# A change to a kernel

A Trainium2 kernel in raw Bass. Each change is traced through the code before it is run; then its result is given, and at the end why.

## The inputs

From the reference program:

~~~python
D_MODEL = 1024
BATCH = 1
SEQ = 512
DEPTH = 2
N_A_LAYERS = DEPTH // 2
N_B_LAYERS = DEPTH - N_A_LAYERS
N_HEADS = 8
A_HEAD_DIM = 64
A_QK_WIDTH = N_HEADS * 2 * A_HEAD_DIM
A_V_WIDTH = N_HEADS * 2 * A_HEAD_DIM
B_GROUPS = ((128, 1), (512, 4), (2048, 16))
B_NUM_GROUPS = len(B_GROUPS)
B_HEAD_DIM = 64
B_QK_WIDTH = B_NUM_GROUPS * N_HEADS * B_HEAD_DIM
B_OUT_WIDTH = N_HEADS * B_HEAD_DIM
Q_BLOCK = 128
REL_BUCKETS = 32
REL_MAX_EXACT = 16
REL_MAX_DIST = 2048
MOE_GROUPS = 4
MOE_EXPERTS_PER_GROUP = 8
MOE_EXPERTS = MOE_GROUPS * MOE_EXPERTS_PER_GROUP
MOE_TOP_K = 2
MOE_HIDDEN = 512
MOE_BLOCK = 128
EPS = 1e-6
kernel_name = 'hybrid_yoco_diffattn_dilated_hmoe'
_drawn_inputs = setup_inputs
def setup_inputs(seed: int = 0) -> dict:
    key = jax.random.key(seed)
    ks = jax.random.split(key, 28)
    D = D_MODEL
    def nrm(k, shape, scale):
        return jax.random.normal(k, shape, jnp.float32) * scale
    def gain(k, shape):
        return 1.0 + 0.02 * jax.random.normal(k, shape, jnp.float32)
    return {
        'x': nrm(ks[0], (BATCH, SEQ, D), 1.0),
        'c': nrm(ks[1], (BATCH, D), 1.0),
        'rel_bias': nrm(ks[2], (REL_BUCKETS, N_HEADS), 0.5),
        'ada_w': nrm(ks[3], (DEPTH, D, 6 * D), 0.02),
        'ada_b': nrm(ks[4], (DEPTH, 6 * D), 0.02),
        'norm_attn': gain(ks[5], (DEPTH, D)),
        'norm_ffn': gain(ks[6], (DEPTH, D)),
        'a_w_qkv': nrm(ks[7], (N_A_LAYERS, D, 2 * A_QK_WIDTH + A_V_WIDTH), D ** -0.5),
        'a_q_norm': gain(ks[8], (N_A_LAYERS, A_HEAD_DIM)),
        'a_k_norm': gain(ks[9], (N_A_LAYERS, A_HEAD_DIM)),
        'a_lambda': nrm(ks[10], (N_A_LAYERS, 4, A_HEAD_DIM), 0.1),
        'a_subln': gain(ks[11], (N_A_LAYERS, 2 * A_HEAD_DIM)),
        'a_w_o': nrm(ks[12], (N_A_LAYERS, A_V_WIDTH, D), A_V_WIDTH ** -0.5),
        'kv_norm': gain(ks[13], (D,)),
        'kv_ada_w': nrm(ks[14], (D, 2 * D), 0.02),
        'kv_ada_b': nrm(ks[15], (2 * D,), 0.02),
        'kv_w': nrm(ks[16], (D, 2 * B_QK_WIDTH), D ** -0.5),
        'kv_k_norm': gain(ks[17], (B_NUM_GROUPS, B_HEAD_DIM)),
        'b_w_q': nrm(ks[18], (N_B_LAYERS, D, B_QK_WIDTH), D ** -0.5),
        'b_q_norm': gain(ks[19], (N_B_LAYERS, B_NUM_GROUPS, B_HEAD_DIM)),
        'b_w_o': nrm(ks[20], (N_B_LAYERS, B_OUT_WIDTH, D), B_OUT_WIDTH ** -0.5),
        'moe_w_group': nrm(ks[21], (DEPTH, D, MOE_GROUPS), D ** -0.5),
        'moe_b_group': nrm(ks[22], (DEPTH, MOE_GROUPS), 0.01),
        'moe_w_expert': nrm(ks[23], (DEPTH, D, MOE_EXPERTS), D ** -0.5),
        'moe_b_expert': nrm(ks[24], (DEPTH, MOE_EXPERTS), 0.01),
        'moe_w_gate': nrm(ks[25], (DEPTH, MOE_EXPERTS, D, MOE_HIDDEN), D ** -0.5),
        'moe_w_up': nrm(ks[26], (DEPTH, MOE_EXPERTS, D, MOE_HIDDEN), D ** -0.5),
        'moe_w_down': nrm(ks[27], (DEPTH, MOE_EXPERTS, MOE_HIDDEN, D), MOE_HIDDEN ** -0.5),
    }
def setup_inputs(seed=0):
    import zlib
    import numpy as np
    out = dict(_drawn_inputs(seed))
    spreads = {}
    factors = {'norm_attn': 7.802,
     'a_q_norm': 8.0,
     'a_k_norm': 6.35,
     'a_subln': 3.907,
     'kv_norm': 8.0,
     'kv_ada_b': 6.49,
     'kv_k_norm': 8.0,
     'b_q_norm': 8.0,
     'moe_b_group': 3.868,
     'moe_b_expert': 5.536}
    for name, (base, spread) in spreads.items():
        noise = np.random.default_rng([zlib.crc32(name.encode()), seed]).standard_normal(out[name].shape)
        drawn = base * np.exp(spread * noise) if base else spread * noise
        out[name] = jnp.asarray(drawn.astype(out[name].dtype))
    for name, factor in factors.items():
        out[name] = (out[name] * factor).astype(out[name].dtype)
    return out
~~~

## The kernel

This version passes the check below. Parts that the changes do not touch are left out, as marked.

~~~python
import math
from contextlib import ExitStack
import numpy as np
import concourse.bass as bass
from concourse import mybir
F32 = mybir.dt.float32
I32 = mybir.dt.int32
ALU = mybir.AluOpType
ACT = mybir.ActivationFunctionType
AX = mybir.AxisListType
ds = bass.ds
P = 128
D = 1024
S = 512
LAYERS = 2
KC = D // P
TC = S // P
# ... lines 18 to 21 left out
NG, PER_G, E, HID = 4, 8, 32, 512
# ... lines 23 to 32 left out
C_ID, C_TRI, C_ONE = 0, 128, 256
# ... lines 34 to 42 left out
FIXED = 2
WIDE, PAIRS, FOURS = 4, 6, 4
NARROW = WIDE + 2 * PAIRS
NB = WIDE + PAIRS + FOURS
# ... lines 47 to 49 left out
def halves(p):
    return 2 if COLS[p] == 0 else 1 if COLS[p] <= WIDE else 2 if COLS[p] < WIDE + PAIRS else 4
def rank_of(p, half):
    if COLS[p] == 0:
        return half
    first = {1: FIXED + COLS[p] - 1, 2: FIXED + WIDE + 2 * (COLS[p] - WIDE - 1), 4: NARROW + 4 * (COLS[p] - WIDE - PAIRS)}
# ... lines 56 to 129 left out
def constants():
# ... lines 131 to 139 left out
    c[:, C_KEY:C_KEY + E] = (np.maximum(FIXED - np.arange(E), 0) << 18) - np.arange(E)
# ... lines 141 to 145 left out
    c[:, C_KCOL] = (np.maximum(FIXED - np.arange(P), 0) << 18) - np.arange(P)
# ... lines 147 to 156 left out
        self.eng, self.sem, self.base, self.n, self.it, self.per = eng, sem, 0, 0, 0, 0
# ... lines 158 to 168 left out
        self.sem, self.base = sem, base
    def __call__(self, value):
        return self.sem, value + self.base
def program(nc, t, const, masks, buckets, out):
    with ExitStack() as ctx:
# ... lines 174 to 185 left out
        W = sb("W", [P, 3840])
        C = sb("C", [P, C_END])
# ... lines 188 to 201 left out
        slot_gate, gatec = sb("slot_gate", [P, NB]), sb("gatec", [P, 1])
# ... lines 203 to 205 left out
        tok = sb("tok", [P, NB], I32)
        token = sb("token", [P, NB])
        eid = sb("eid", [P, E], I32)
        psum = ctx.enter_context(nc.psum_tensor("psum", [P, 8 * 512], F32))
        bank = [psum[:, 512 * i:512 * (i + 1)] for i in range(8)]
# ... lines 211 to 213 left out
        tri, ones = C[:, C_TRI:C_TRI + P], C[:, C_ONE:C_ONE + P]
# ... lines 215 to 236 left out
        counts = dict(
# ... lines 238 to 241 left out
            wo_pe=2 * TC, y_added=2 * TC, x_re_in=16, diag=2, gate_pe=2, gate_row=4,
            ss2=TC, arg2=TC, root2=TC, xn2=TC, xt2_pe=KC, ht2=KC + KC // 2 + 2, ht2_v=KC // 2 + 2, xn_out=16,
            rw_in=64, route_pe=3, route_e=2, route_e_done=2, picked=4, rank_pe=4, ranks_read=1,
            tab_f=1, tab_pe=1, tok_ready=1, eid_ready=1, flag_ready=1, g_zero=1,
# ... lines 246 to 250 left out
        t1_in, t1_pe, t1_copy = sem("t1_in"), sem("t1_pe"), sem("t1_copy")
# ... lines 252 to 299 left out
        ov_names = ["w", "g", "xr_pe", "xr_t", "gu_pe", "silu", "hid", "hid_pe", "hid_t", "dn_pe", "y", "scat", "step",
                    "tab_f", "tab_pe", "tok", "step_dve", "step_tab"]
# ... lines 302 to 344 left out
        def _(sp):
# ... lines 346 to 374 left out
            for l in range(LAYERS):
# ... lines 376 to 400 left out
                for i, (p, kind, half) in enumerate(MOE_ORDER):
                    r = rank_of(p, half)
                    if r < FIXED:
# ... lines 404 to 455 left out
        def _(pool):
# ... lines 457 to 481 left out
            for l in range(LAYERS):
# ... lines 483 to 529 left out
                pool.wait_ge(*s["tok_ready"](1))
                for p in (1, 2):
                    gather(tok[:, column(p)], p % 2, s["gath"][p % 2].sem)
                pool.wait_ge(*s["flag_ready"](1))
                for p in range(1, NB - 2):
                    b = p % 2
                    pool.wait_ge(*s["xr_pe"](p * 2 + 2))
                    gather(tok[:, column(p + 2)], b, s["gath"][b].sem)
                most = pool.value_load(flag[0:1, 0:1], min_val=0, max_val=S)
                with pool.If(most > 0):
                    main_step, step = step, Steps(pool, o["step"].sem)
# ... lines 541 to 544 left out
                    pool.wait_ge(*o["tok"](OV_ROUNDS))
# ... lines 546 to 563 left out
        def _(act):
# ... lines 565 to 585 left out
            for l in range(LAYERS):
# ... lines 587 to 612 left out
                if l == 0:
# ... lines 614 to 667 left out
                    for n in range(UNITS0 + 6):
# ... lines 669 to 694 left out
                        if n == 28:
                            act.wait_ge(*s["gate_pe"](1))
                            act.wait_ge(row_out, 16 * N_ROWS)
                            for i in range(2):
                                act.activation(by_eights(ga_row[0])[:, 4 * i:4 * i + 4, :], bank[3 + i].rearrange("p (j q) -> p j q", j=4),
                                               ACT.Identity).then_inc(s["gate_row"].sem, 1)
# ... lines 701 to 782 left out
                if l == 1:
                    act.wait_ge(*s["gate_pe"](1))
                    for i in range(2):
                        act.activation(by_eights(ga_row[1])[:, 4 * i:4 * i + 4, :], bank[6 + i].rearrange("p (j q) -> p j q", j=4),
                                       ACT.Identity).then_inc(s["gate_row"].sem, 1)
# ... lines 788 to 820 left out
                for i in range(2):
                    act.activation(by_eights(gf_row)[:, 4 * i:4 * i + 4, :], bank[5 + i].rearrange("p (j q) -> p j q", j=4),
                                   ACT.Identity).then_inc(s["gate_row"].sem, 1)
# ... lines 824 to 874 left out
        def _(dve):
# ... lines 876 to 900 left out
            for l in range(LAYERS):
# ... lines 902 to 1133 left out
                dve.wait_ge(*s["gate_row"](2))
# ... lines 1135 to 1159 left out
                OHS = W[:, 3072:3328].rearrange("p (a n) -> p a n", n=E)
                OHW = W[:, 0:2 * A * E].rearrange("p (a n) -> p a n", n=2 * E)
                EM = W[:, 528:656].rearrange("p (c n) -> p c n", c=TC)
                M3 = W[:, 656:784].rearrange("p (c n) -> p c n", c=TC)
                ranks = bank[1][:, 0:TC * E].rearrange("p (c n) -> p c n", c=TC)
                R2, OV = W[:, 3328:3456], W[:, 3456:3584]
                key, rank, base, extra = (W[:, 3584 + 32 * i:3616 + 32 * i] for i in range(4))
                wide_more, wide_base = (W[:, 784 + 32 * i:816 + 32 * i] for i in (3, 4))
                first_at, fixed_less = W[:, 3776:3784], W[:, 3784:3816]
                at_slot, n_ge, at_row, over_by = (W[:, 3712 + 8 * i:3720 + 8 * i] for i in range(4))
                ov_row = W[:, 3744:3744 + A * OV_ROUNDS]
                PR = W[:, 0:A * E].rearrange("p (a n) -> p a n", n=E)
                GE = W[:, 256:256 + A * (NB + 1)].rearrange("p (a n) -> p a n", n=NB + 1)
                OB = W[:, 432:432 + 2 * A * NB].rearrange("p (a n) -> p a n", n=2 * NB)
                over_total = W[:, 784:784 + E]
                above, below = W[0:E, 816:816 + E], W[0:E, 848:848 + E]
                key_col, rank_col = W[0:E, 880:881], W[0:E, 881:882]
                gmax, gidx, m1, i1, m2, i2 = (small2[:, 0:4], small2[:, 4:8], small2[:, 8:12], small2[:, 12:16],
                                              small2[:, 16:20], small[:, 0:4])
                eg = small2[:, 20:36].rearrange("p (c n) -> p c n", c=TC)
                e21 = small2[:, 36:40]
                gsum, gw, den, p1 = small[:, 4:8], small[:, 8:12], small[:, 12:16], small[:, 16:20]
                pen = small[:, 20:36]
                pen3 = pen.rearrange("p (c n) -> p c n", c=TC)
                def over(a, n):
                    return a.unsqueeze(2).broadcast_to([P, TC, n])
                def per_chunk(a, n):
                    return a.unsqueeze(1).broadcast_to([P, TC, n])
                step(dve.tensor_tensor(LG, bank[2][:, 0:TC * NR].rearrange("p (c n) -> p c n", c=TC),
                                       per_chunk(rbias[:, :], NR), ALU.add))
                iog, ioe = per_chunk(C[:, C_IG:C_IG + NG], NG), per_chunk(C[:, C_IE:C_IE + E], E)
                step(dve.tensor_reduce(gmax, gl, AX.X, ALU.max))
                step(dve.tensor_tensor(EQG, gl, over(gmax, NG), ALU.is_equal))
                step(dve.tensor_tensor(EQG, EQG, iog, ALU.mult))
                step(dve.tensor_reduce(gidx, EQG, AX.X, ALU.min))
                step(dve.tensor_tensor(pen3, iog, over(gidx, NG), ALU.is_equal))
                dve.tensor_tensor(eg, gl, over(gmax, NG), ALU.subtract).then_inc(s["route_e"].sem, 1)
                step(dve.tensor_scalar(pen, pen, -NEG, NEG, ALU.mult, ALU.add))
                step(dve.tensor_tensor(EM.rearrange("p c (g n) -> p c g n", g=NG),
                                       el.rearrange("p c (g n) -> p c g n", g=NG),
                                       pen3.unsqueeze(3).broadcast_to([P, TC, NG, PER_G]), ALU.add))
                for i, (m, ix) in enumerate(((m1, i1), (m2, i2))):
                    step(dve.tensor_reduce(m, EM, AX.X, ALU.max))
                    step(dve.tensor_tensor(EQ, EM, over(m, E), ALU.is_equal))
                    step(dve.tensor_tensor(EQ, EQ, ioe, ALU.mult))
                    step(dve.tensor_reduce(ix, EQ, AX.X, ALU.min))
                    step(dve.tensor_tensor(OH[i], ioe, over(ix, E), ALU.is_equal))
                    if i == 0:
                        step(dve.scalar_tensor_tensor(EM, OH[0], 2 * NEG, EM, ALU.mult, ALU.add))
                dve.tensor_tensor(M3, OH[0], OH[1], ALU.add).then_inc(s["picked"].sem, 1)
                dve.tensor_tensor(e21, m2, m1, ALU.subtract).then_inc(s["route_e"].sem, 1)
                dve.wait_ge(*s["route_e_done"](1))
                step(dve.tensor_reduce(gsum, eg, AX.X, ALU.add))
                step(dve.reciprocal(gw, gsum))
                dve.wait_ge(*s["route_e_done"](2))
                step(dve.tensor_scalar(den, e21, 1.0, None, ALU.add))
                step(dve.reciprocal(p1, den))
                step(dve.tensor_tensor(gates[:, 0, :], p1, gw, ALU.mult))
                step(dve.tensor_tensor(gates[:, 1, :], gates[:, 0, :], e21, ALU.mult))
                def weigh(a, n):
                    return dve.tensor_tensor(a[:, :, n:2 * n], a[:, :, 0:n],
                                             gates[:, :, :].rearrange("p i c -> p (i c)").unsqueeze(2).broadcast_to([P, A, n]), ALU.mult)
                def ids(n):
                    return C[:, C_AID:C_AID + A].unsqueeze(2).broadcast_to([P, A, n])
                def across(a, n):
                    return a.unsqueeze(1).broadcast_to([P, n, E])
                dve.wait_ge(*s["rank_pe"](1))
                total = bank[0][:, 2 * E:3 * E]
                dve.scalar_tensor_tensor(key, total, float(E), C[:, C_KEY:C_KEY + E], ALU.mult, ALU.add)
                step(dve.tensor_scalar(key_col, bank[0][0:E, 3 * E:3 * E + 1], float(E), C[0:E, C_KCOL:C_KCOL + 1], ALU.mult, ALU.add))
                num = C[0:E, C_NUM:C_NUM + E]
                step(dve.tensor_scalar(below, key[0:E, :], key_col, None, ALU.is_gt))
                step(dve.tensor_reduce(rank_col, below, AX.X, ALU.add))
                dve.tensor_scalar(below, num, rank_col, C[0:E, C_NCOL:C_NCOL + 1], ALU.is_equal, ALU.mult).then_inc(s["picked"].sem, 1)
                dve.tensor_scalar(above, key[0:E, :], key_col, None, ALU.is_lt).then_inc(s["picked"].sem, 1)
                dve.wait_ge(*s["rank_pe"](3))
                dve.tensor_copy(eid[:, :], bank[0][:, 0:E]).then_inc(s["eid_ready"].sem, 1)
                step(dve.scalar_tensor_tensor(first_at.rearrange("p (c e) -> p c e", c=TC), M3[:, :, 0:FIXED], float(-P),
                                              ranks[:, :, 0:FIXED], ALU.mult, ALU.add))
                dve.tensor_tensor(FIRST.rearrange("p (a n) -> p a n", n=2 * QP),
# ... lines 1240 to 1251 stand in the diff
                R3, OV3 = (a.rearrange("p (c n) -> p c n", c=TC) for a in (R2, OV))
                dve.tensor_tensor(OV3, ranks, across(extra, TC), ALU.subtract)
                step(dve.scalar_tensor_tensor(R3, across(base, TC), float(QP), ranks, ALU.mult, ALU.add))
                step(dve.tensor_scalar(EQ, OV3, float(QP), 8192.0, ALU.is_ge, ALU.mult))
                step(dve.tensor_tensor(R3, R3, EQ, ALU.add))
                OH4, PR4 = (a.rearrange("p (i c) n -> p i c n", i=2) for a in (OHS, PR))
                step(dve.tensor_tensor(PR4, OH4, R3.unsqueeze(1).broadcast_to([P, 2, TC, E]), ALU.mult))
                step(dve.tensor_reduce(at_slot, PR, AX.X, ALU.add))
                step(dve.tensor_tensor(GE, at_slot.unsqueeze(2).broadcast_to([P, A, NB + 1]),
                                       C[:, C_THR:C_THR + NB + 1].unsqueeze(1).broadcast_to([P, A, NB + 1]), ALU.is_ge))
                step(dve.tensor_tensor(OB[:, :, 0:NB], GE[:, :, 0:NB], GE[:, :, 1:NB + 1], ALU.subtract))
                step(weigh(OB, NB))
                dve.tensor_tensor(OB[:, :, 0:NB], OB[:, :, 0:NB], ids(NB), ALU.mult)
                step(dve.tensor_reduce(n_ge, GE, AX.X, ALU.add))
                step(dve.scalar_tensor_tensor(at_row, n_ge, float(-P), at_slot, ALU.mult, ALU.add))
                for a in range(A):
                    at = 2048 + a * P
                    ins = dve.tensor_scalar(W[:, at:at + P], C[:, C_IOTA:C_IOTA + P], at_row[:, a:a + 1], None, ALU.is_equal)
                ins.then_inc(s["tab_f"].sem, 1)
                step(dve.tensor_tensor(PR4, OH4, OV3.unsqueeze(1).broadcast_to([P, 2, TC, E]), ALU.mult))
                step(dve.tensor_reduce(over_by, PR, AX.X, ALU.add))
                step(dve.tensor_tensor(over_total, total, extra, ALU.subtract))
                dve.tensor_reduce(pen[:, 0:1], over_total, AX.X, ALU.max).then_inc(s["ranks_read"].sem, 1)
                def slot_table(value, n, to_gate, to_dst, to_tok, signal, at):
                    dve.tensor_copy(to_gate, value[:, n:2 * n])
                    if to_dst is not None:
                        dve.tensor_scalar(to_dst, value[:, 0:n], float(UNUSED), None, ALU.add)
# ... lines 1279 to 1293 stand in the diff
                step(dve.tensor_tensor(token[:, :], W[:, 912:912 + NB], W[:, 912 + E:912 + E + NB], ALU.add))
                for c in range(TC):
                    ins = dve.tensor_scalar(TOKENS[:, c * P:(c + 1) * P], C[:, C_IOTA:C_IOTA + P], float(P * (c + 1)), None, ALU.add)
                step(ins)
                if l == 0:
                    def every_head(a):
                        return a.unsqueeze(1).broadcast_to([P, H, P])
                    dve.wait_ge(row_in, 16 * N_ROWS)
                    step(dve.tensor_tensor(modall[:, 48:80], modall[:, 48:80], colK[:, 0:4 * KC], ALU.add))
                    for which, at, gain in ((2, kvm[:, 8:16], 4 * KC), (0, mods[1][:, 8:16], 5 * KC)):
                        scales(scls[:, 1], which, at, colK[:, gain:gain + KC])
                    dve.wait_ge(t1_copy, 2)
                    dve.tensor_tensor(T3[:, :, P:2 * P], T3[:, :, 0:P], every_head(T1_MASKS[:, P:2 * P]), ALU.add)
                    dve.tensor_tensor(T3[:, :, 2 * P:3 * P], T3[:, :, 2 * P:3 * P], every_head(T1_MASKS[:, 0:P]), ALU.add).then_inc(t1_copy, 1)
                def hidden(e):
                    dve.wait_ge(*s["silu"](e + 1))
                    dve.wait_ge(*s["gu_pe"](e * 2 + 2))
                    dve.tensor_tensor(four(HIDDEN), four(HIDDEN), by_fours(bank[4 + e % 2]), ALU.mult).then_inc(s["hid"].sem, 1)
                def hidden_t(e):
                    dve.wait_ge(*s["hid_pe"](e + 1))
                    if e:
                        dve.wait_ge(*s["dn_pe"](e * 2))
                    dve.tensor_copy(HIDDEN_T, bank[1][:, :]).then_inc(s["hid_t"].sem, 1)
                def pick(p):
                    if p >= 2:
                        dve.wait_ge(*s["sum_pe"](2 * TC * (p - 1)))
                    dve.tensor_scalar(PICK[p % 2], TOKENS, token[:, COLS[p]:COLS[p] + 1], None, ALU.is_equal).then_inc(s["picks"].sem, 1)
                def y_out(p):
                    if p == 0:
                        dve.wait_ge(*s["gate_row"](4))
                    else:
                        dve.wait_ge(*s["sum_pe"](2 * TC * p))
                    for hf in range(2):
                        cols = slice(hf * HALF, (hf + 1) * HALF)
                        dve.wait_ge(*s["dn_pe"](p * 2 + hf + 1))
                        dve.scalar_tensor_tensor(Y[:, cols], bank[6 + hf], slot_gate[:, COLS[p]:COLS[p] + 1],
                                                 gf_row[:, cols], ALU.mult, ALU.mult).then_inc(s["y_evac"].sem, 1)
                def add_sum(p, hf, c):
                    cols = slice(hf * HALF, (hf + 1) * HALF)
                    if p == 0:
                        dve.wait_ge(*s["y_added"](2 * TC))
                    else:
                        dve.wait_ge(*s["summed"](2 * TC * (p - 1) + TC * hf + c + 1))
                    dve.wait_ge(*s["sum_pe"](2 * TC * p + TC * hf + c + 1))
                    return dve.tensor_tensor(x3[:, c, cols], x3[:, c, cols], sum_bank(p, hf, c), ALU.add)
                def add_sums(p):
                    for hf in range(2):
                        for c in range(TC):
                            add_sum(p, hf, c).then_inc(s["summed"].sem, 1)
                hidden(0)
                hidden_t(0)
                pick(0)
                y_out(0)
                add_sums(0)
                hidden(1)
                for p in range(1, NB - 2):
                    hidden_t(p)
                    pick(p)
                    hidden(p + 1)
                    y_out(p)
                    if p == NB - 3:
                        hidden_t(NB - 2)
                        pick(NB - 2)
                    add_sums(p)
                y_out(NB - 2)
                add_sums(NB - 2)
                pick(NB - 1)
                hidden(NB - 1)
                hidden_t(NB - 1)
                y_out(NB - 1)
                def add_rows(c, signal, at):
                    step(dve.tensor_tensor(x3[:, c, :], x3[:, c, :], at[:, 0:D], ALU.add))
                    dve.tensor_tensor(x3[:, c, :], x3[:, c, :], at[:, D:2 * D], ALU.add).then_inc(signal, 1)
                dve.wait_ge(*s["summed"](2 * TC * (NB - 1)))
                most = dve.value_load(flag[0:1, 0:1], min_val=0, max_val=S)
                with dve.If(most > 0):
                    for bb in range(OV_ROUNDS):
                        if bb:
                            dve.wait_ge(*o["tab_pe"](bb))
                        rows_at = ov_row[:, A * bb:A * (bb + 1)]
                        main_step, step = step, Steps(dve, o["step_dve"].sem)
                        step.base = bb if bb == 0 else bb + 2
                        step(dve.tensor_scalar(rows_at, over_by, float(-QP - P - P * bb), None, ALU.add))
# ... lines 1377 to 1384 left out
                        ins.then_inc(o["tab_f"].sem, 1)
                        dve.wait_ge(*o["tab_pe"](bb + 1))
# ... lines 1387 to 1389 left out
                        slot_table(bank[2][:, 0:2 * E], E, gate_ov[:, cols], dst_ov[:, cols], tok_ov[:, cols], o["tok"].sem, 3072 - 64)
# ... lines 1391 to 1425 left out
        def _(pe):
# ... lines 1427 to 1441 left out
            def mod_pair(pair):
                pe.wait_ge(mod_sum, 2 * pair + 2)
                pe.wait_ge(mod_col, 4 + 2 * pair)
                for q in range(2):
                    ins = pe.matmul(bank[6][32 * q:32 * (q + 1), :], ones[:, 0:32], ACC[q], start=True, stop=True)
# ... lines 1447 to 1461 left out
            for l in range(LAYERS):
# ... lines 1463 to 1472 left out
                if l == 0:
# ... lines 1474 to 1562 left out
                    for n in range(UNITS0 + 6):
# ... lines 1564 to 1604 left out
                        if n == 28:
                            pe.wait_ge(*s["logits"](STEPS0))
                            pe.wait_ge(*s["diag"](1))
                            for i in range(2):
                                ins = pe.matmul(bank[3 + i], ones, ga_diag[0][:, 4 * i:4 * i + 4, :], start=True, stop=True)
                            ins.then_inc(s["gate_pe"].sem, 1)
                        elif n == 29:
# ... lines 1612 to 1614 left out
                            for u in (4, 5):
                                pe.wait_ge(*s["gate_row"](u - 3))
# ... lines 1617 to 1629 left out
                else:
# ... lines 1631 to 1649 left out
                    def half_reduce(g):
# ... lines 1651 to 1654 left out
                        for q in range(4):
                            ins = pe.matmul(bank[6][32 * q:32 * (q + 1), 256 * (g % 2):256 * (g % 2 + 1)], ones[:, 0:32],
# ... lines 1657 to 1778 left out
                    for i in range(2):
                        ins = pe.matmul(bank[6 + i], ones, ga_diag[1][:, 4 * i:4 * i + 4, :], start=True, stop=True)
                    ins.then_inc(s["gate_pe"].sem, 1)
                    for _ in range(3):
                        pe.matmul(bank[5], ones, C[:, 0:512], start=True, stop=True)
# ... lines 1784 to 1796 left out
                                            start=(k == 0), stop=(k == 3))
                        if ks[-1] == 3:
                            ins.then_inc(s["wo_pe"].sem, 1)
                    weight_rows(0)
                    weight_rows(1)
                    pe.wait_ge(o_t, 1)
                    weight_rows(2)
                    arrived(pe, AT["wo", 1, 0])
                    pe.wait_ge(*s["gate_row"](2))
                    for k in range(4):
                        pe.wait_ge(o_t, k + 1)
                        for u in range(4):
                            out_part(u, range(k, k + 1))
                        if k == 0:
                            pe.wait_ge(o_t, 2)
                            weight_rows(3)
                    for u in range(4, 2 * TC):
                        if u == 6:
                            early_turns()
                        if u >= 6:
                            pe.wait_ge(*s["y_added"](u - 1))
                        out_part(u, range(4))
                def stay_warm(n):
                    for _ in range(n):
                        pe.matmul(bank[7], ones, C[:, 0:512], start=True, stop=True)
                pe.wait_ge(*s["ht2"](KC))
                pe.wait_ge(*s["xn2"](3))
                def late_turns(c):
                    for k in range(KC):
                        at = 256 * (k % 2) + (c - 2) * P
                        ins = pe.transpose(bank[2 + k // 2][:, at:at + P], xn3[:, c, k * P:(k + 1) * P], ident)
                        if c == 3 and k % 2:
                            ins.then_inc(s["xt2_pe"].sem, 1)
                def logit_part(to, cols, j):
                    for i, k in enumerate(((0, 2), (1, 3), (4, 6), (5, 7))[j]):
                        ins = pe.matmul(to[64 * i:64 * (i + 1), 0:256], rw3[:, k, :], HT2[l][:, k, cols],
                                        start=(j == 0), stop=(j == KC // 2 - 1))
                    if j == KC // 2 - 1:
                        ins.then_inc(s["route_pe"].sem, 1)
                late_turns(2)
                pe.wait_ge(*s["rw_in"](64))
                pe.wait_ge(rw_clear, 1)
                pe.wait_ge(*s["y_added"](7))
                for j in range(KC // 2):
                    logit_part(bank[0], slice(0, 256), j)
                pe.wait_ge(*s["xn2"](TC))
                late_turns(3)
                for j in range(KC // 2):
                    pe.wait_ge(*s["ht2"](KC + j + 2))
                    pe.wait_ge(*s["ht2_v"](j + 1))
                    logit_part(bank[1], slice(256, 512), j)
                pe.wait_ge(*s["ht2"](KC + KC // 2 + 2))
                pe.wait_ge(*s["ht2_v"](KC // 2 + 1))
                for c in range(TC):
                    ins = pe.matmul(bank[2][:, c * NR:(c + 1) * NR], LT[:, c * P:(c + 1) * P], C[:, C_SEL:C_SEL + NR],
                                    start=True, stop=True)
                ins.then_inc(s["route_pe"].sem, 1)
                stay_warm(2)
                pe.wait_ge(*s["diag"](2))
                for i in range(2):
                    ins = pe.matmul(bank[5 + i], ones, ga_diag[l][:, 4 * i:4 * i + 4, :], start=True, stop=True)
                ins.then_inc(s["gate_pe"].sem, 1)
                if l == 0:
                    pe.wait_ge(t1_in, 32)
                    for i in range(2):
                        ins = pe.matmul(bank[3 + i], T1_MASKS[:, 2 * P:3 * P], T1_HANKEL[:, S * i:S * (i + 1)],
                                        start=True, stop=True)
                    ins.then_inc(t1_pe, 1)
                pe.wait_ge(*s["picked"](1))
                m3 = W[:, 656:784].rearrange("p (c n) -> p c n", c=TC)
                for c in range(TC):
                    pe.matmul(bank[0][:, 2 * E:3 * E], ones, m3[:, c, :], start=(c == 0), stop=(c == TC - 1))
                for c in range(TC):
                    ins = pe.matmul(bank[0][0:E, 3 * E:3 * E + 1], m3[:, c, :], ones[:, 0:1], start=(c == 0), stop=(c == TC - 1))
                ins.then_inc(s["rank_pe"].sem, 1)
                for c in range(TC - 1):
                    pe.matmul(bank[1][:, (c + 1) * E:TC * E], ones, m3[:, c, :].unsqueeze(1).broadcast_to([P, TC - 1 - c, E]),
                              start=(c == 0), stop=False)
                pe.matmul(bank[1][:, E:TC * E], tri, m3[:, 1:TC, :], start=False, stop=True)
                pe.matmul(bank[1][:, 0:E], tri, m3[:, 0, :], start=True, stop=True).then_inc(s["rank_pe"].sem, 1)
# ... lines 1877 to 1883 stand in the diff
                for r in range(2):
                    for q in range(4):
                        k = 4 * r + q
                        for c in range(TC):
# ... lines 1888 to 1900 stand in the diff
                    if r == 0:
                        pe.wait_ge(*s["gath"][b](16 * ((p + 1) // 2)))
                    pe.wait_ge(*s["xr_t"](p * 2 + r - 1))
                    for q in range(4):
                        k = 4 * r + q
                        ins = pe.transpose(bank[0][:, q * P:(q + 1) * P], V[:, b * D + k * P:b * D + (k + 1) * P], ident)
                    ins.then_inc(s["xr_pe"].sem, 1)
                def gate_up(p, between=None):
                    b, n = p % 2, halves(p)
                    w = P // n
                    pe.wait_ge(*s["xr_t"](p * 2 + 1))
                    if p >= 2:
                        pe.wait_ge(*s["hid"](p - 1))
                    for i, kind in enumerate("gu"):
                        if p >= 2:
# ... lines 1916 to 1921 stand in the diff
                        for k in range(KC):
                            if p == 0 and i == 0 and k == 4:
                                pe.wait_ge(*s["ht2_v"](KC // 2 + 2))
                            for half, x in enumerate(at):
                                col = 2 * D + b * D + k * P + half * w
                                ins = pe.matmul(bank[2 + 2 * i + b][half * w:(half + 1) * w, :], V[:, col:col + w],
                                                slot3(x)[:, k, :], start=(k == 0), stop=(k == KC - 1))
                        ins.then_inc(s["gu_pe"].sem, 1)
                def hidden_t(p):
                    pe.wait_ge(*s["hid"](p + 1))
                    if p:
                        pe.wait_ge(*s["hid_t"](p))
                    for k in range(4):
                        ins = pe.transpose(bank[1][:, k * P:(k + 1) * P], HIDDEN[:, k * P:(k + 1) * P], ident)
                    ins.then_inc(s["hid_pe"].sem, 1)
                def down(p):
                    n = halves(p)
                    w = P // n
                    if 0 < p < NB - 2:
                        rows(p + 2, 0)
                    at = [m + MOE_AT[p, "d", half] for half in range(n)]
                    for x in at:
                        arrived(pe, x)
                    pe.wait_ge(*s["hid_t"](p + 1))
                    if p:
                        pe.wait_ge(*s["y_evac"](p * 2))
                    for hf in range(2):
                        if hf and p + 2 < NB:
                            rows(p + 2, 1 if p else 0)
                        if hf and p == NB - 3:
                            hidden_t(NB - 2)
                        for k in range(4):
                            for half, x in enumerate(at):
                                col = k * P + half * w
                                ins = pe.matmul(bank[6 + hf][half * w:(half + 1) * w, :], HIDDEN_T[:, col:col + w],
                                                slot3(x, 4)[:, k, hf * HALF:(hf + 1) * HALF],
                                                start=(k == 0), stop=(k == 3))
                        ins.then_inc(s["dn_pe"].sem, 1)
                    if p == 0:
                        rows(2, 1)
                def token_sums(p):
                    pe.wait_ge(*s["picks"](p + 1))
                    for hf in range(2):
                        pe.wait_ge(*s["y_evac"](2 * p + hf + 1))
                        for c in range(TC):
                            if p < NB - 1 and hf * TC + c >= 2:
                                pe.wait_ge(*s["summed"](2 * TC * p + hf * TC + c - 1))
                            pe.matmul(sum_bank(p, hf, c), PICK[p % 2][:, c * P:(c + 1) * P], Y[:, hf * HALF:(hf + 1) * HALF],
                                      start=True, stop=True).then_inc(s["sum_pe"].sem, 1)
                gate_up(0)
                pe.wait_ge(*s["tok_ready"](1))
                pe.wait_ge(*s["ranks_read"](1))
                rows(1, 0)
                hidden_t(0)
                rows(1, 1)
                down(0)
                gate_up(1)
                token_sums(0)
                for p in range(1, NB):
                    if p < NB - 2:
                        gate_up(p + 1, between=p)
                        down(p)
                        token_sums(p)
                    elif p == NB - 2:
                        down(p)
                        token_sums(p)
                        gate_up(p + 1)
                    else:
                        hidden_t(p)
                        down(p)
                most = pe.value_load(flag[0:1, 0:1], min_val=0, max_val=S)
                with pe.If(most > 0):
                    pe.wait_ge(*s["y_evac"](2 * NB))
                    ohs = W[:, 0:4 * TC * E].rearrange("p (a n) -> p a n", n=2 * E)
                    for bb in range(OV_ROUNDS):
                        pe.wait_ge(*o["tab_f"](bb + 1))
                        if bb:
                            pe.wait_ge(*o["tok"](bb))
                        for a in range(2 * TC):
                            ins = pe.matmul(bank[2][:, 0:2 * E], W[:, 2048 + a * P:2048 + (a + 1) * P], ohs[:, a, :],
                                            start=(a == 0), stop=(a == 2 * TC - 1))
                        ins.then_inc(o["tab_pe"].sem, 1)
                    pe.wait_ge(*o["tok"](OV_ROUNDS))
# ... lines 2005 to 2056 left out
~~~

## The check

Each version is built for the chip and then run in the instruction-level simulator with its race detector on. The run must end, and the outputs must be finite and agree with the reference within bounds. A version can fail by a data race, a semaphore race, a deadlock, NaN or inf, wrong values, a read of memory that it has not written, or a refusal by the build. The simulator fills memory that was never written with NaN and refuses most reads of bytes that still belong to an earlier tile.

## Change 1, to the kernel above

~~~diff
--- before.py
+++ after.py
@@ -1240,12 +1240,12 @@
                                   C[:, C_IOTA:C_IOTA + 2 * QP].unsqueeze(1).broadcast_to([P, A, 2 * QP]),
                                   first_at.unsqueeze(2).broadcast_to([P, A, 2 * QP]), ALU.is_equal).then_inc(s["picked"].sem, 1)
                 dve.wait_ge(*s["rank_pe"](4))
-                step(dve.tensor_scalar(rank, bank[2][:, 64:64 + E], float(-FIXED), None, ALU.add))
+                step(dve.tensor_scalar(rank, bank[4][:, 64:64 + E], float(-FIXED), None, ALU.add))
                 dve.tensor_scalar(extra, rank, float(NARROW - FIXED), float(QP), ALU.is_lt, ALU.mult)
                 dve.scalar_tensor_tensor(base, rank, float(NARROW - FIXED), rank, ALU.min, ALU.add)
                 dve.tensor_scalar(wide_more, rank, float(WIDE), float(2 * QP), ALU.is_lt, ALU.mult)
                 dve.tensor_scalar(fixed_less, rank, 0.0, float(-2 * QP), ALU.is_lt, ALU.mult)
-                step(dve.tensor_scalar(wide_base, bank[2][:, 64:64 + E], float(FIXED), float(FIXED + WIDE), ALU.max, ALU.min))
+                step(dve.tensor_scalar(wide_base, bank[4][:, 64:64 + E], float(FIXED), float(FIXED + WIDE), ALU.max, ALU.min))
                 dve.tensor_tensor(extra, extra, wide_more, ALU.add)
                 step(dve.scalar_tensor_tensor(base, wide_base, 2.0, base, ALU.mult, ALU.add))
                 step(dve.tensor_tensor(extra, extra, fixed_less, ALU.add))
@@ -1279,15 +1279,15 @@
                     step(dve.tensor_scalar(W[:, at:at + n], value[:, 0:n], float(UNUSED), None, ALU.add))
                     step(dve.tensor_scalar(W[:, at + E:at + E + n], W[:, at:at + n], float(S), float(-S), ALU.is_ge, ALU.mult))
                     dve.tensor_tensor(to_tok, W[:, at:at + n], W[:, at + E:at + E + n], ALU.add).then_inc(signal, 1)
-                dve.wait_ge(*s["tab_pe"](1))
-                slot_table(bank[6][:, 0:2 * NB], NB, slot_gate[:, :], None, tok[:, :], s["tok_ready"].sem, 912)
-                dve.wait_ge(*s["tok_ready"](1))
                 dve.wait_ge(*s["xr_pe"](2))
                 for q in range(4):
                     k = 4 + q
                     ins = dve.tensor_scalar(V[:, 2 * D + k * P:2 * D + (k + 1) * P], bank[3][:, q * P:(q + 1) * P],
                                             scl[:, 1, k:k + 1], mod[:, 24 + k:25 + k], ALU.mult, ALU.add)
                 ins.then_inc(s["ht2_v"].sem, 1)
+                dve.wait_ge(*s["tab_pe"](1))
+                slot_table(bank[6][:, 0:2 * NB], NB, slot_gate[:, :], None, tok[:, :], s["tok_ready"].sem, 912)
+                dve.wait_ge(*s["tok_ready"](1))
                 dve.wait_ge(*s["ranks_read"](1))
                 dve.tensor_scalar(flag[:, :], pen[:, 0:1], float(-QP), 0.0, ALU.add, ALU.max).then_inc(s["flag_ready"].sem, 1)
                 dve.wait_ge(*s["flag_ready"](1))
@@ -1877,7 +1877,7 @@
                 pe.wait_ge(*s["picked"](2))
                 pe.matmul(bank[0][:, 0:E], ones[0:E, :], W[0:E, 848:848 + E], start=True, stop=True).then_inc(s["rank_pe"].sem, 1)
                 pe.wait_ge(*s["picked"](3))
-                pe.matmul(bank[2][:, 64:64 + E], ones[0:E, :], W[0:E, 816:816 + E], start=True, stop=True).then_inc(s["rank_pe"].sem, 1)
+                pe.matmul(bank[4][:, 64:64 + E], ones[0:E, :], W[0:E, 816:816 + E], start=True, stop=True).then_inc(s["rank_pe"].sem, 1)
                 pe.wait_ge(*s["picked"](4))
                 if l == 0:
                     pe.wait_ge(t1_copy, 2)
@@ -1888,13 +1888,14 @@
                             ins = pe.matmul(bank[(7, 3)[r]][:, q * P:(q + 1) * P], xn3[:, c, k * P:(k + 1) * P],
                                             FIRST[:, c * P:(c + 1) * P], start=(c == 0), stop=(c == TC - 1))
                     ins.then_inc(s["xr_pe"].sem, 1)
-                pe.wait_ge(*s["gate_row"](4))
-                ob = W[:, 432:432 + 4 * TC * NB].rearrange("p (a n) -> p a n", n=2 * NB)
-                pe.wait_ge(*s["tab_f"](1))
-                for a in range(2 * TC):
-                    ins = pe.matmul(bank[6][:, 0:2 * NB], W[:, 2048 + a * P:2048 + (a + 1) * P], ob[:, a, :],
-                                    start=(a == 0), stop=(a == 2 * TC - 1))
-                ins.then_inc(s["tab_pe"].sem, 1)
+                def slot_sums():
+                    pe.wait_ge(*s["gate_row"](4))
+                    ob = W[:, 432:432 + 4 * TC * NB].rearrange("p (a n) -> p a n", n=2 * NB)
+                    pe.wait_ge(*s["tab_f"](1))
+                    for a in range(2 * TC):
+                        ins = pe.matmul(bank[6][:, 0:2 * NB], W[:, 2048 + a * P:2048 + (a + 1) * P], ob[:, a, :],
+                                        start=(a == 0), stop=(a == 2 * TC - 1))
+                    ins.then_inc(s["tab_pe"].sem, 1)
                 m = AT["moe", l, 0]
                 def rows(p, r):
                     b = p % 2
@@ -1916,6 +1917,8 @@
                             pe.wait_ge(*s["summed"](2 * TC * (p - 2) + 7 + i))
                         if i and between is not None:
                             hidden_t(between)
+                        if i and p == 0:
+                            slot_sums()
                         at = [m + MOE_AT[p, kind, half] for half in range(n)]
                         for x in at:
                             arrived(pe, x)
~~~

### Trace

1. The hunks in order.
 - DVE: `rank` and `wide_base` read `bank[4][:, 64:64 + E]` in place of bank 2.
 - DVE: the tok `slot_table` block (`tab_pe`, bank 6, `tok_ready`) moves below the block that waits `xr_pe(2)`, reads bank 3 and increments `ht2_v`.
 - PE: the fourth `rank_pe` matmul writes bank 4, columns 64 to 95.
 - PE: the slot matmuls (waits `gate_row(4)` and `tab_f(1)`, write bank 6, increment `tab_pe`) become `slot_sums()`.
 - PE: `slot_sums()` is called in `gate_up(0)` at i = 1, before the weights' `arrived`.

2. Does any reader still expect bank 2? The only producer of columns 64:96 is the PE matmul after `picked(3)`. The readers are the two DVE lines after `rank_pe(4)`. All three changed together. TensorE writes PSUM with 32 fp32 columns inside one bank, `start=True, stop=True`, and VectorE reads one PSUM input: legal. The fourth `rank_pe` increment is still that matmul's (1 after the totals, 2 after `tri`, 3 after `below`, 4 here).

3. Does the new order deadlock? PE runs: four rank groups, `picked(4)`, `t1_copy`, two first-row loops giving `xr_pe` 1 and 2, then `gate_up(0)`.
 - At i = 0, k = 4, PE waits `ht2_v(KC // 2 + 2)` = `ht2_v(6)`.
 - DVE now does that increment after only `xr_pe(2)`, which PE gave before `gate_up(0)`.
 - PE reaches i = 1, waits `gate_row(4)` and `tab_f(1)`, both already due, and gives `tab_pe(1)`. DVE then runs the slot table and gives `tok_ready(1)`; PE waits for that after `gate_up(0)`.
 With the old DVE order, PE at k = 4 would have waited for DVE while DVE waited on `tab_pe`; moving the DVE block breaks that cycle.

4. Bank 2 in `gate_up(0)`. Index `2 + 2 * i + b` gives bank 2 for i = 0 and bank 4 for i = 1. Bank 2's last reader is the `LG` add, which precedes `picked(1)` through the DVE chain. The rank row has left bank 2, so skipping `tab_f` before i = 0 is covered.

5. Bank 4 at i = 1. The `wide_base` read must be over before PE overwrites the bank. `slot_sums()` waits `tab_f(1)`, which DVE increments after stepped work following both reads, and it stands before the i = 1 matmuls. That line closes it.

6. Bank 6. `slot_sums()` writes columns 0 to 27 after `gate_row(4)`, so the ACT copies out of banks 5 and 6 have finished. DVE reads them before `tok_ready(1)`. `down(0)` writes bank 6 only after PE's `tok_ready(1)` wait. `gate_up(0)` itself touches banks 2 and 4. No clash there.

7. Who else holds bank 4 when the rank matmul runs? For l = 1, `late_turns` filled banks 2 to 5, and PE waited `ht2(14)` and `ht2_v(5)` before the logits matmuls. For l = 0 there is a further user: `ins = pe.matmul(bank[3 + i], T1_MASKS..., T1_HANKEL...)` for i = 0, 1 fills banks 3 and 4 and increments `t1_pe`. The results are evacuated and signalled by `t1_copy` reaching 2.
 PE order in layer 0 is then: T1 matmuls, `picked(1)`, totals, `picked(2)`, bank 0, `picked(3)`, bank 4 columns 64:96, `picked(4)`, and only then `pe.wait_ge(t1_copy, 2)`. That wait used to guard the first later write of bank 3, and now comes one matmul too late for bank 4.

8. Could another chain order the T1 copy before `picked(3)`? DVE increments `picked` for `above` after `rank_pe(1)` and after `route_e_done(2)`. DVE waits `t1_copy` only far below, just before the mask adds, so it gives nothing directly. If the copier is ACT and its copies precede the second route exponential on its strict FIFO, `route_e_done(2)` would carry them into `picked(3)`. Those ACT lines are left out. `rank_pe` and `picked(1)` to `picked(3)` show no printed link to `t1_copy`. Without such a link the write clobbers 32 columns of a bank still being read, and the Trainium skill's PSUM page treats even disjoint columns of one bank and quadrant as a collision between engines.

9. The moved PE reads of W. `slot_sums()` reads W[2048:3072] and W[432:656]. Formerly these reads preceded all of `gate_up(0)` on PE, so anything that waited for `gu_pe(1)` came after them. Now `gu_pe(1)` is given at the end of i = 0, before `slot_sums()`. The ACT silu for p = 0 may start on `gu_pe(1)` and writes HIDDEN, whose placement is left out. If HIDDEN has its own tensor nothing follows; if it lies in those parts of W, nothing printed orders the two. This remains unsettled.

10. DVE's own writes around it. The bank 3 block writes V[2D+512 : 3D], which PE reads from k = 4 on behind `ht2_v(6)`. Scratch at W[912:] and W[944:] is outside OB's range (432 + 224 = 656) and outside the one-hots at 2048, so it does not touch what `slot_sums()` reads. `slot_gate` and `tok` are still written before `tok_ready(1)`, ahead of pool's gathers.

11. Layer 1. `gate_up(0)` again waits `tab_f(1)` under that layer's base before bank 4, and there is no T1 use, so the exposure in step 7 belongs to layer 0 only.

12. Weighing. Deadlock, the bank 2 hand-over and the i = 1 write of bank 4 close on printed lines. What stays open is the layer 0 rank write into bank 4, ahead of `pe.wait_ge(t1_copy, 2)`; only an unseen order on the copying engine could save it. The W reads behind `gu_pe(1)` rank second. Both would show as unordered access, so the forecast is a data race on bank 4, with real uncertainty from the omitted ACT lines.

Verdict before the run: it fails with a data race (chance of passing: 42 in 100).

### Result

The version failed with a data race.

~~~text
PsumBankConflict: PSUM bank conflict (core 0): PE WRITE(psum) and the earlier Activation READ(psum) both use PSUM bank 4, partitions 0-31, and nothing orders them: the earlier instruction is Activation instruction #285 and engine PE is only synchronized with Activation instructions through #281.
Prior Instruction I-2772 : ACT Activation out=[dt.float32@T_set+2048:[[4096, 128], [512, 4], [1, 128]]] in=[dt.float32@psum_set+2048:[[4096, 128], [1, 512]], 0, 1, 0] func=ActivationFunctionType.Identity  update:S[t1_copy]++1
Current Instruction I-8118 :  PE Matmult wait:S[picked]>=3 out=[dt.float32@psum_set+2112:[[4096, 128], [1, 32]]] in=[dt.float32@W_set+816:[[3840, 32], [1, 32]], dt.float32@C_set+256:[[810, 32], [1, 128]]] start_tensor_calc=True stop_tensor_calc=True tile_size=(32, 128) tile_position=(0, 0)  update:S[rank_pe]++1
~~~

## Trying a fix

Step 7 found it: PE I-8118 writes bank 4, columns 64 to 95, after `picked` 3, while Activation I-2772 (#285, PE synchronized through #281) still reads bank 4 before incrementing `t1_copy`. The wait on `t1_copy` must precede that matmul.

~~~diff
--- before.py
+++ after.py
@@ -1878,8 +1878,8 @@
                 pe.matmul(bank[0][:, 0:E], ones[0:E, :], W[0:E, 848:848 + E], start=True, stop=True).then_inc(s["rank_pe"].sem, 1)
                 pe.wait_ge(*s["picked"](3))
+                if l == 0:
+                    pe.wait_ge(t1_copy, 2)
                 pe.matmul(bank[4][:, 64:64 + E], ones[0:E, :], W[0:E, 816:816 + E], start=True, stop=True).then_inc(s["rank_pe"].sem, 1)
                 pe.wait_ge(*s["picked"](4))
-                if l == 0:
-                    pe.wait_ge(t1_copy, 2)
                 for r in range(2):
                     for q in range(4):
~~~

Both T1 copies are now complete before PE writes bank 4, and the same wait still covers the bank 3 write in the first-row loop. No count changes. A deadlock would need the copies to depend on `rank_pe(4)` or `picked(4)`, which is unlikely. The larger risk is step 9: the silu behind `gu_pe(1)` may write parts of W that `slot_sums()` still reads. Chance of passing: 77 in 100.

The patched version passed the check.

The patched version passes, so the check accepts the order that the hoisted wait gives. It was not run on a chip. The patch cures the fault and keeps every move of the change; in layer 0 the fourth rank matmul, and with it the DVE work behind `rank_pe(4)`, now waits for both T1 copies. That these copies need neither `rank_pe(4)` nor `picked(4)` was a guess at left-out lines, and the run met no deadlock. No other printed place needs the same mend.

## Why change 1 failed

The rule comes from the message and the Trainium skill's PSUM page: two engines that use one bank and quadrant must be ordered, whichever columns they touch. In the original kernel the rank row went to bank 2, whose earlier reader, the `LG` add, precedes `picked(1)`. Bank 4 was not written again until after the `t1_copy` wait.

A chip can be harmed (not run): if the accesses overlap, the PSUM page gives `PSUM_COLLISION` and wrong reads. Even without a same-cycle collision, a late copy would take rank values in columns 64 to 95 of the data bound for `T_set`.

The trace in hindsight. Steps 7 and 8 decided it, and they hold. Step 2's "only producer" is true of the rank row alone: `late_turns(2)` writes columns 0 to 127 of bank 2 earlier, and the `LG` add reads that bank too, which changes nothing in the hand-over. Step 8 had to leave ACT's order open; the message settles that the copier is ACT and that `picked(3)` does not carry its copy of bank 4. Step 9's suspicion, reads of W after `gu_pe(1)`, applies equally to the patched version, which keeps `slot_sums()` in that place and ran without a reported race; where HIDDEN lies is still not printed.

To carry over. When a small result is moved to another PSUM bank, list every earlier user of that bank in each layer, conditional blocks included, and check that each other engine's earlier accesses to it are ordered before the new write, by a wait that stands before the write or by a chain of other signals. Check also that the bank's next write is ordered after the last read of the moved result.
